# A change to a kernel

A Trainium2 kernel in raw Bass. Each change is traced through the code before it is run; then its result is given, and at the end why.

## The inputs

From the reference program:

~~~python
D_MODEL = 1024
BATCH = 1
SEQ = 512
DEPTH = 1
N_META = 16
CHUNK = 128
ROPE_BASE = 10000.0
EPS = 1e-6
MLA_HEADS = 8
MLA_Q_LORA = 384
MLA_KV_LORA = 256
MLA_NOPE = 64
MLA_ROPE = 32
MLA_V = 64
MLA_QK = MLA_NOPE + MLA_ROPE
RET_HEADS = 8
RET_DK = 64
RET_DV = 128
PEER_HEADS = 8
PEER_NKEYS = 128
PEER_EXPERTS = PEER_NKEYS * PEER_NKEYS
PEER_DQ = 128
PEER_TOPK = 16
PEER_BLOCK = 256
IN_SIZES = (MLA_Q_LORA, MLA_KV_LORA, MLA_ROPE, RET_HEADS * RET_DK, RET_HEADS * RET_DK,
            RET_HEADS * RET_DV, RET_HEADS * RET_DV, D_MODEL, D_MODEL)
IN_WIDTH = sum(IN_SIZES)
GLA_HEADS = 4
GLA_DK = 64
GLA_DV = 128
GLA_GATE_RANK = 16
GLA_GATE_TAU = 16.0
GLA_CHUNK = 64
GLA_QK = GLA_HEADS * GLA_DK
GLA_V = GLA_HEADS * GLA_DV
ATTN_HEADS = 8
ATTN_HEAD_DIM = 64
ATTN_DIM = ATTN_HEADS * ATTN_HEAD_DIM
DILATED_PAIRS = ((128, 1), (512, 4), (2048, 16))
ATTN_BLOCK = 128
MIX_WIDTH = GLA_V + ATTN_DIM
IN_WIDTH_2 = sum(IN_SPLITS)
D_FF = 2816
CONV_WIDTH = 3
N_MOD = 6
def setup_inputs(seed=0):
    out = dict(first_inputs(seed))
    for name, value in second_inputs(seed + 1).items():
        if name != "x":
            out[name + "_2"] = value
    return out
def setup_inputs(seed=0):
    import zlib
    import numpy as np
    out = dict(_drawn_inputs(seed))
    spreads = {}
    factors = {'g_q_lora': 7.537,
     'g_kv_lora': 6.575,
     'g_qk_q': 7.953,
     'g_qk_k': 7.256,
     'g_ret_gn': 3.468,
     'norm1_g_2': 8.0,
     'gla_b_gate_2': 8.0,
     'gla_norm_g_2': 8.0,
     'q_norm_g_2': 8.0,
     'k_norm_g_2': 8.0,
     'norm2_g_2': 8.0,
     'conv_b_2': 8.0}
    for name, (base, spread) in spreads.items():
        noise = np.random.default_rng([zlib.crc32(name.encode()), seed]).standard_normal(out[name].shape)
        drawn = base * np.exp(spread * noise) if base else spread * noise
        out[name] = __import__('jax').numpy.asarray(drawn.astype(out[name].dtype))
    for name, factor in factors.items():
        out[name] = (out[name] * factor).astype(out[name].dtype)
    return out
~~~

## The kernel

This version passes the check below. Parts that the changes do not touch are left out, as marked.

~~~python
from contextlib import ExitStack
import numpy as np
import concourse.bass as bass
from concourse import mybir
from concourse.alu_op_type import AluOpType as ALU
ACT = mybir.ActivationFunctionType
AX = mybir.AxisListType
F32 = mybir.dt.float32
F32R = mybir.dt.float32r
U32 = mybir.dt.uint32
P = 128
D = 1024
KD = D // P
# ... lines 14 to 19 left out
BANK = 512
# ... lines 21 to 23 left out
PEER_H, NKEYS, TOPK = 8, 128, 16
PICKS = PEER_H * TOPK
HALF = SEQ // 2
# ... lines 27 to 29 left out
NF = DFF // P
# ... lines 31 to 55 left out
    mult = (delta <= 128).astype(int) + (delta % 4 == 0) + (delta % 16 == 0)
# ... lines 57 to 212 left out
def project(nc, name, hs, jobs):
    RAW, CUT, AHEAD = 8, 8, 3
    with Phase(nc, name) as ph:
# ... lines 216 to 245 left out
        def _(pe):
            for u, (i, k) in enumerate(units):
# ... lines 248 to 251 left out
                for j, dst in enumerate(outs[i]):
# ... lines 253 to 255 left out
                    first, last = k == 0, k == KD - 1
                    if out[0] == "tok":
                        rows, col, _ = dst
                        bank = acc[0:rows, o % 8, 0:n]
                        pe.matmul(bank, hs[:, 0, k, col:col + rows], hi[:, 0:n], start=first, stop=False)
                        pe.matmul(bank, hs[:, 0, k, col:col + rows], lo[:, 0:n], start=False, stop=False)
                        ins = pe.matmul(bank, hs[:, 1, k, col:col + rows], hi[:, 0:n], start=False, stop=last)
                    else:
                        c = slice(j * P, min((j + 1) * P, n))
                        bank = acc[0:c.stop - c.start, o % 8, :]
                        pe.matmul(bank, hi[:, c], hs[:, 0, k, 0:SEQ], start=first, stop=False)
                        pe.matmul(bank, hi[:, c], hs[:, 1, k, 0:SEQ], start=False, stop=False)
                        ins = pe.matmul(bank, lo[:, c], hs[:, 0, k, 0:SEQ], start=False, stop=last)
                    if last:
# ... lines 270 to 307 left out
def out_project(nc, name, actT, w_dram, kchunks, resid, gate=None, out_dram=None):
    R = 2
    steps = kchunks // R
    with Phase(nc, name) as ph:
# ... lines 312 to 321 left out
        def _(sp):
            def load(r, i):
                sp.dma_start(raw[:, r, :], w_dram[bass.ds((i * R + r) * P, P), :]).then_inc(landed[r], 16)
            for r in range(R):
                load(r, 0)
            with sp.Fori(1, steps) as i:
# ... lines 328 to 336 left out
        def _(act):
            def split(r, i, first=False):
                act.wait_ge(landed[r], (i + 1) * 16)
                if not first:
                    act.wait_ge(used, (i - 1) * R + r + 1)
                act.activation(acut[:, r, 0:1, :], actT[:, bass.ds(i * R + r, 1), :], ACT.Copy)
                act.activation(wcut[:, r, 0, :], raw[:, r, :], ACT.Copy).then_inc(hi_made, 1)
            for r in range(R):
                split(r, 0, first=True)
            with act.Fori(1, steps) as i:
# ... lines 347 to 349 left out
        def _(pe):
            def chunk(r, i, first=False, last=False):
                pe.wait_ge(lo_made, i * R + r + 1)
                for t in range(NT):
                    rows = slice(t * P, (t + 1) * P)
                    for h in range(2):
                        cols = slice(h * BANK, (h + 1) * BANK)
                        bank = acc[:, 2 * t + h, :]
                        pe.matmul(bank, acut[:, r, 0, rows], wcut[:, r, 0, cols], start=first, stop=False)
                        pe.matmul(bank, acut[:, r, 0, rows], wcut[:, r, 1, cols], start=False, stop=False)
                        ins = pe.matmul(bank, acut[:, r, 1, rows], wcut[:, r, 0, cols], start=False, stop=last)
                        if last:
                            ins.then_inc(done, 1)
                if not last:
                    ins.then_inc(used, 1)
            for r in range(R):
                chunk(r, 0, first=(r == 0))
            with pe.Fori(1, steps - 1) as i:
                for r in range(R):
                    chunk(r, i)
            for r in range(R):
                chunk(r, steps - 1, last=(r == R - 1))
        @block.vector
        def _(dve):
            with dve.Fori(0, steps) as i:
                for r in range(R):
                    dve.wait_ge(hi_made, i * R + r + 1)
                    dve.tensor_tensor(acut[:, r, 1:2, :], actT[:, bass.ds(i * R + r, 1), :], acut[:, r, 0:1, :].bitcast(F32), ALU.subtract)
# ... lines 378 to 388 left out
def attention(nc, name, consts, qT, kT, v, vmeta, table_dram, meta, scale, oT):
# ... lines 390 to 393 left out
    with Phase(nc, name) as ph:
# ... lines 395 to 402 left out
        S = ph.ps("S", [P, 2, 2 * BANK])
# ... lines 404 to 415 left out
        def _(pe):
            def score(u):
                h, n = units[u]
                L = meta + (n + 1) * P
# ... lines 420 to 422 left out
                first = min(L, BANK)
                ins = pe.matmul(S[:, u % 2, 0:first], q, kT(h)[:, 0:first], start=True, stop=True)
# ... lines 425 to 462 left out
        def _(dve):
            def bias(u):
                h, n = units[u]
                L = meta + (n + 1) * P
# ... lines 467 to 472 left out
            def norm(u):
                h, n = units[u]
                L = meta + (n + 1) * P
# ... lines 476 to 493 left out
        def _(act):
            def expo(u):
                h, n = units[u]
                L = meta + (n + 1) * P
# ... lines 498 to 542 left out
        S = ph.ps("S", [P, 3, BANK])
# ... lines 544 to 900 left out
def peer_up(nc, consts, half, xs, wq_dram, u_dram, keys_dram, iota_dram, act_buf, picksT):
    ident = consts["ident"]
    C, KU = 2, KD // 2
    R = 2 * C
    Q = PEER_H // C
    steps = Q + NKEYS // C
# ... lines 907 to 916 left out
    with Phase(nc, f"up{half}") as ph:
# ... lines 918 to 942 left out
        S = ph.ps("S", [P, 4, BANK])
# ... lines 944 to 954 left out
        def _(sp):
            def load(r, i, src):
                ks = slice(KU * (r % 2), KU * (r % 2) + KU)
                sp.dma_start(raw[:, r], src[bass.ds(i * C + r // 2, 1), :, ks].rearrange("o p k e -> (o p) k e")).then_inc(landed[r], 16)
# ... lines 959 to 966 left out
            for lo, hi, pool in ((Q, POOL + 1, True), (POOL + 1, steps, False)):
                with sp.Fori(lo, hi) as i:
# ... lines 969 to 972 left out
        def _(act):
            def split(r, i, first=False):
                act.wait_ge(landed[r], (i + 1) * 16)
                if not first:
# ... lines 977 to 981 left out
            def gelu(b, c):
                act.wait_ge(used, 2 * (c + H) + 2)
                act.activation(act_buf[:, bass.ds(c, 1), :], acc[:, b:b + 1, 0:HALF], ACT.Gelu).then_inc(out, 1)
# ... lines 985 to 1001 left out
            def store(t):
                act.wait_ge(turned, t + 1)
                ins = act.activation(picksT[:, :, t * P:(t + 1) * P], T[:, 0:3 * P].rearrange("p (j t) -> p j t", j=3), ACT.Copy)
                ins.then_inc(stored, 1)
            for r in range(R):
                split(r, 0, first=True)
# ... lines 1008 to 1018 left out
            last = Q + 1
            for at, serve, t in sorted([(COPY[t], copy_scores, t) for t in range(TILES)] + [(EXP[t], exponent, t) for t in range(TILES)] +
                                       [(STORE[t], store, t) for t in range(TILES)], key=lambda x: x[0]):
                with act.Fori(last, at + 1) as i:
                    step(i)
                serve(t)
                last = at + 1
            with act.Fori(last, steps) as i:
# ... lines 1027 to 1029 left out
        def _(pool):
            with pool.Fori(0, POOL) as i:
# ... lines 1032 to 1035 left out
        def _(dve):
# ... lines 1037 to 1091 left out
            with dve.Fori(POOL, steps) as i:
# ... lines 1093 to 1096 left out
        def _(pe):
            def unit(r, i, pool, first=False):
                wait_lo(pe, i, r, pool)
                if r % 2 == 0 and not first:
# ... lines 1101 to 1120 left out
                pe.wait_ge(picked, t + 1)
                if t >= 1:
                    pe.wait_ge(stored, t)
                for i in range(3):
                    ins = pe.transpose(T[:, i * P:(i + 1) * P], picks[:, i, :], ident[:])
                ins.then_inc(turned, 1)
            for r in range(R):
                unit(r, 0, True, first=True)
            last = 1
            for at, serve, t in sorted([(SCORE[t], score, t) for t in range(TILES)] + [(TURN[t], turn, t) for t in range(TILES)], key=lambda x: x[0]):
                with pe.Fori(last, at + 1) as i:
                    for r in range(R):
                        unit(r, i, True)
                serve(t)
                last = at + 1
            for lo, hi, pool in ((last, POOL, True), (POOL, steps, False)):
                with pe.Fori(lo, hi) as i:
                    for r in range(R):
                        unit(r, i, pool)
def peer_gate(nc, half, iota_dram, picksT, act_buf):
    G = 4
    steps = HALF // (2 * G)
    e2T, e1T, gateT = (picksT[:, j, :] for j in range(3))
    with Phase(nc, f"gate{half}") as ph:
        scalars = ph.sb("scalars", [P, 2, 2, G // 2])
        iota = ph.sb("iota", [P, P])
        minus = ph.sb("minus", [P, HALF])
        square = ph.sb("square", [P, 2, G // 2, P])
        hot1 = ph.sb("hot1", [P, 2, G, P])
        hot2 = ph.sb("hot2", [P, 2, G, P])
        acc = ph.ps("acc", [P, 2, BANK])
        names = ("loaded", "negated", "squared", "built_dve", "built_act", "fetched", "built_pool", "done", "out")
        loaded, negated, squared, built_dve, built_act, fetched, built_pool, done, out = (ph.sem(n) for n in names)
        block = ph.block()
        @block.sync
        def _(sp):
            sp.dma_start(iota[:], iota_dram).then_inc(loaded, 16)
        @block.vector
        def _(dve):
            def hots(r, i):
                t = (i * 2 + r) * G
                dve.tensor_tensor(hot2[:, r], bc(iota[:], 1, G), bc(e2T[:, bass.ds(t, G)], 2, P), ALU.is_equal).then_inc(built_dve, 1)
            def weigh(r, i):
                a = act_buf[:, :, bass.ds((i * 2 + r) * G, G)]
                dve.tensor_tensor(a, acc[:, r, :].rearrange("p (g e) -> p e g", g=G), a, ALU.mult).then_inc(out, 1)
            dve.tensor_scalar(minus[:], gateT[:], -1.0, None, ALU.mult).then_inc(negated, 1)
            dve.wait_ge(loaded, 16)
            hots(0, 0)
            with dve.Fori(0, steps - 1) as i:
                hots(1, i)
                dve.wait_ge(done, 2 * i + 1)
                weigh(0, i)
                hots(0, i + 1)
                dve.wait_ge(done, 2 * i + 2)
                weigh(1, i)
            hots(1, steps - 1)
            dve.wait_ge(done, 2 * steps - 1)
            weigh(0, steps - 1)
            dve.wait_ge(done, 2 * steps)
            weigh(1, steps - 1)
        @block.scalar
        def _(act):
            def hots(r, i, first=False):
                if not first:
                    act.wait_ge(done, 2 * i + r - 1)
                for g in range(G // 2):
                    t = (i * 2 + r) * G + G // 2 + g
                    ins = act.activation(square[:, r, g, :], iota[:], ACT.Square, bias=e1T[:, bass.ds(t, 1)], scale=-1.0)
                ins.then_inc(squared, 1)
                act.wait_ge(squared, 2 * i + r + 1)
                for g in range(G // 2):
                    t = (i * 2 + r) * G + G // 2 + g
                    ins = act.activation(hot1[:, r, G // 2 + g, :], square[:, r, g, :], ACT.Relu, bias=gateT[:, bass.ds(t, 1)], scale=minus[:, bass.ds(t, 1)])
                ins.then_inc(built_act, 1)
            act.wait_ge(loaded, 16)
            act.wait_ge(negated, 1)
            hots(0, 0, first=True)
            hots(1, 0, first=True)
            with act.Fori(1, steps) as i:
                hots(0, i)
# ... lines 1201 to 1221 stand in the diff
                n = 2 * i + r + 1
                pe.wait_ge(built_dve, n)
                pe.wait_ge(built_act, n)
                pe.wait_ge(built_pool, n)
                for g in range(G):
                    ins = pe.matmul(acc[:, r, g * P:(g + 1) * P], hot1[:, r, g, :], hot2[:, r, g, :], start=True, stop=True)
                ins.then_inc(done, 1)
            products(0, 0)
            products(1, 0)
            with pe.Fori(1, steps) as i:
                for r in range(2):
                    pe.wait_ge(out, 2 * i + r - 1)
                    products(r, i)
def peer_down(nc, half, v_dram, act_buf, resid, c_dram, w_dram, mod):
    C = 2
    R = 2 * C
    steps = NKEYS // C
    SUMS = 3 * KD
    with Phase(nc, f"down{half}") as ph:
        raw = ph.sb("raw", [P, R, BANK])
        vcut = ph.sb("vcut", [P, R, 2, BANK], F32R)
        acut = ph.sb("acut", [P, C, 2, HALF], F32R)
        cond = ph.sb("cond", [P, D])
        ada = ph.sb("ada", [P, D])
        junk = ph.sb("junk", [P, D])
        total = ph.sb("total", [P, 1])
        Y = ph.ps("Y", [P, 4, BANK])
        landed = [ph.sem(f"landed{r}") for r in range(R)]
        names = ("hi_made", "lo_made", "used", "added", "c_loaded", "c_active", "ada_loaded", "summed", "noted")
        hi_made, lo_made, used, added, c_loaded, c_active, ada_loaded, summed, noted = (ph.sem(n) for n in names)
        block = ph.block()
        @block.sync
        def _(sp):
            def load(r, i):
                h = r % 2
                sp.dma_start(raw[:, r:r + 1, :], v_dram[:, bass.ds(i * C + r // 2, 1), h * BANK:(h + 1) * BANK]).then_inc(landed[r], 16)
            def step(i):
                for r in range(R):
                    sp.wait_ge(lo_made, (i - 1) * R + r + 1)
                    load(r, i)
            for r in range(R):
                load(r, 0)
            sp.dma_start(cond[:], c_dram.partition_broadcast(P)).then_inc(c_loaded, 16)
            sp.dma_start(ada[:], w_dram[half * SUMS * P:(half * SUMS + 1) * P, :]).then_inc(ada_loaded, 16)
            step(1)
            with sp.Fori(1, SUMS) as j:
                step(2 * j)
                sp.wait_ge(summed, j)
                sp.dma_start(ada[:], w_dram[bass.ds((half * SUMS + j) * P, P), :]).then_inc(ada_loaded, 16)
                step(2 * j + 1)
            with sp.Fori(2 * SUMS, steps) as i:
                step(i)
        @block.scalar
        def _(act):
            def split(r, i, first=False):
                b = r // 2
                if r % 2 == 0:
                    if not first:
                        act.wait_ge(used, (i - 1) * R + r + 2)
                    act.activation(acut[:, b, 0:1, :], act_buf[:, bass.ds(i * C + b, 1), :], ACT.Copy)
                act.wait_ge(landed[r], (i + 1) * 16)
                act.activation(vcut[:, r, 0, :], raw[:, r, :], ACT.Copy).then_inc(hi_made, 1)
            for r in range(R):
                split(r, 0, first=True)
            act.wait_ge(c_loaded, 16)
            act.activation(cond[:], cond[:], ACT.Silu).then_inc(c_active, 1)
            with act.Fori(1, steps) as i:
                for r in range(R):
                    split(r, i)
        @block.vector
        def _(dve):
            def step(i):
                for r in range(R):
                    b = r // 2
                    dve.wait_ge(hi_made, i * R + r + 1)
                    if r % 2 == 0:
                        dve.tensor_tensor(acut[:, b, 1:2, :], act_buf[:, bass.ds(i * C + b, 1), :], acut[:, b, 0:1, :].bitcast(F32), ALU.subtract)
                    dve.tensor_tensor(vcut[:, r, 1, :], raw[:, r, :], vcut[:, r, 0, :].bitcast(F32), ALU.subtract).then_inc(lo_made, 1)
            step(0)
            dve.wait_ge(c_active, 1)
            with dve.Fori(0, SUMS) as j:
# ... lines 1303 to 1307 left out
                dve.tensor_copy(mod[:, bass.ds(half * SUMS + j, 1)], total[:]).then_inc(noted, 1)
                dve.wait_ge(noted, j + 1)
            with dve.Fori(2 * SUMS + 1, steps) as i:
# ... lines 1311 to 1317 left out
        def _(pe):
            def unit(r, i, first=False, last=False):
                h, b = r % 2, r // 2
                pe.wait_ge(lo_made, i * R + r + 1)
                for t in range(2):
                    bank, rows = Y[:, 2 * t + h, :], slice(t * P, (t + 1) * P)
                    pe.matmul(bank, acut[:, b, 0, rows], vcut[:, r, 0, :], start=first, stop=False)
                    pe.matmul(bank, acut[:, b, 0, rows], vcut[:, r, 1, :], start=False, stop=False)
                    ins = pe.matmul(bank, acut[:, b, 1, rows], vcut[:, r, 0, :], start=False, stop=last)
                ins.then_inc(used, 1)
            for r in range(R):
                unit(r, 0, first=(r < 2))
            with pe.Fori(1, steps - 1) as i:
                for r in range(R):
                    unit(r, i)
            for r in range(R):
                unit(r, steps - 1, last=(r >= 2))
def peer(nc, consts, resid, mod, d):
    for half in range(2):
        with Phase(nc, f"peer{half}") as ph:
            picksT = ph.sb("picksT", [P, 3, HALF])
            with Phase(nc, f"experts{half}") as ph2:
# ... lines 1340 to 1342 left out
                peer_up(nc, consts, half, xs, d["w_peer_q"], d["peer_u"], d["peer_keys"], d["c_iota"], act_buf, picksT)
                peer_gate(nc, half, d["c_iota"], picksT, act_buf)
# ... lines 1345 to 1479 left out
def gla(nc, consts, qkT, v, lowT, grT, d, mixT):
    ident = consts["ident"]
    H, C = GLA_H, GLA_CHUNK
# ... lines 1483 to 1508 left out
        S = ph.ps("S", [P, 2, BANK])
# ... lines 1510 to 1678 left out
def ffn_up(nc, hs, w_dram, cw_dram, cb_dram, gT):
    R = 2
    steps = NF // R
    with Phase(nc, "ffn") as ph:
# ... lines 1683 to 1694 left out
        def _(sp):
            def load(r, i):
                sp.dma_start(raw[:, r], w_dram[bass.ds(i * R + r, 1)].rearrange("o p g k n -> (o p) g k n")).then_inc(landed[r], 16)
# ... lines 1698 to 1701 left out
            with sp.Fori(1, steps) as i:
# ... lines 1703 to 1706 left out
        def _(pe):
# ... lines 1708 to 1718 left out
            with pe.Fori(1, steps) as i:
# ... lines 1720 to 1723 left out
        def _(act):
            def split(r, i, first=False):
                act.wait_ge(landed[r], (i + 1) * 16)
                if not first:
                    act.wait_ge(done, (i - 1) * R + r + 1)
                act.activation(cut[:, r, 0], raw[:, r], ACT.Copy).then_inc(hi_made, 1)
            def chunk(r, i, first=False):
                c = i * R + r
                if not first:
                    act.wait_ge(out, c - R + 1)
                act.wait_ge(done, c + 1)
                for g in range(2):
                    ins = act.activation(u[:, r, g, :], acc[:, 2 * r + g, :], ACT.Identity, bias=cb[:, bass.ds(c * 2 + g, 1)],
                                         scale=cw[:, bass.ds(c * 6 + g * 3 + 2, 1)])
# ... lines 1738 to 1740 left out
            split(0, 0, first=True)
            split(1, 0, first=True)
            act.wait_ge(loaded, 32)
            for r in range(R):
                split(r, 1)
                chunk(r, 0, first=True)
            with act.Fori(1, steps - 1) as i:
# ... lines 1748 to 1750 left out
            for r in range(R):
                chunk(r, steps - 1)
        @block.vector
        def _(dve):
# ... lines 1755 to 1757 left out
            def chunk(r, i):
                c = i * R + r
                dve.wait_ge(biased, c + 1)
                for j, s in ((1, tap1), (0, conved)):
                    lag = 2 - j
                    for g in range(2):
                        ins = dve.scalar_tensor_tensor(u[:, r, g, lag:], acc[:, 2 * r + g, 0:SEQ - lag], cw[:, bass.ds(c * 6 + g * 3 + j, 1)],
# ... lines 1765 to 1770 left out
                dve.tensor_tensor(gT[:, bass.ds(c, 1), :], sl[:, r:r + 1, :], u[:, r, 1:2, :], ALU.mult).then_inc(out, 1)
# ... lines 1772 to 1774 left out
            with dve.Fori(0, steps - 1) as i:
# ... lines 1776 to 1778 left out
            for r in range(R):
                chunk(r, steps - 1)
# ... lines 1781 to 1886 left out
~~~

## The check

Each version is built for the chip and then run in the instruction-level simulator with its race detector on. The run must end, and the outputs must be finite and agree with the reference within bounds. A version can fail by a data race, a semaphore race, a deadlock, NaN or inf, wrong values, a read of memory that it has not written, or a refusal by the build. The simulator fills memory that was never written with NaN and refuses most reads of bytes that still belong to an earlier tile.

## Change 1, to the kernel above

~~~diff
--- before.py
+++ after.py
@@ -1201,21 +1201,28 @@
                 hots(1, i)
         @block.gpsimd
         def _(pool):
-            def hots(r, i, first=False):
+            def fetch(r, i):
+                pool.tensor_copy(scalars[:, r], picksT[:, 1:3, bass.ds((i * 2 + r) * G, G // 2)]).then_inc(fetched, 1)
+            def hots(r, i, first=False, last=False):
                 if not first:
                     pool.wait_ge(done, 2 * i + r - 1)
-                t = (i * 2 + r) * G
-                pool.tensor_copy(scalars[:, r], picksT[:, 1:3, bass.ds(t, G // 2)]).then_inc(fetched, 1)
                 pool.wait_ge(fetched, 2 * i + r + 1)
+                if not last:
+                    if not (first and r == 0):
+                        pool.wait_ge(built_pool, 2 * i + r)
+                    fetch(1 - r, i + r)
                 for g in range(G // 2):
                     ins = pool.tensor_scalar(hot1[:, r, g, :], iota[:], scalars[:, r, 0, g:g + 1], scalars[:, r, 1, g:g + 1], ALU.is_equal, ALU.mult)
                 ins.then_inc(built_pool, 1)
             pool.wait_ge(loaded, 16)
+            fetch(0, 0)
             hots(0, 0, first=True)
             hots(1, 0, first=True)
-            with pool.Fori(1, steps) as i:
+            with pool.Fori(1, steps - 1) as i:
                 hots(0, i)
                 hots(1, i)
+            hots(0, steps - 1)
+            hots(1, steps - 1, last=True)
         @block.tensor
         def _(pe):
             def products(r, i):
~~~

### Trace

1. The diff has one hunk, in the gpsimd body of `peer_gate`.
 - A new `fetch(r, i)` holds the old `tensor_copy` into `scalars[:, r]` from `picksT[:, 1:3, ...]`, with `fetched` +1.
 - `hots` loses its inline copy and `t`, and gains the parameter `last`. After the `fetched` wait it issues a wait on `built_pool` and `fetch(1 - r, i + r)`.
 - A prologue `fetch(0, 0)` is added after the `loaded` wait.
 - The loop becomes `pool.Fori(1, steps - 1)`, and two tail calls use `steps - 1`.
 - Touched: `scalars`, `fetched`, `built_pool`. No PSUM bank is touched, and no shape changes.

2. Numbers used below: SEQ is 512, so HALF = 256, G = 4 and steps = 256 // 8 = 32. Unit n = 2i + r runs 0..63. Slot r of `scalars` ([P, 2, 2, 2] fp32) is 4 values, 16 bytes per partition, so the two slots are disjoint.

3. Does every unit get fetched exactly once, into its own slot?
 - `fetch(0, 0)` gives unit 0.
 - `hots(0, i)` calls `fetch(1, i)`, which is unit 2i + 1.
 - `hots(1, i)` calls `fetch(0, i + 1)`, which is unit 2i + 2.
 - For i = 0 this yields units 1 and 2. For i = 15 it yields 31 and 32. For i = 30, the last loop trip, it yields 61 and 62.
 - The tail `hots(0, 31)` yields unit 63, and `hots(1, 31, last=True)` yields none.
 The total is 64 fetches for 64 units. Slot and parity agree, since unit n + 1 goes to slot 1 - r and is consumed by `hots(1 - r, ...)`.

4. Are the source indices in bounds? The largest is unit 63: `(31 * 2 + 1) * 4` = 252, width 2, ending at 254 of 256. Pool still builds tokens t and t + 1 of each group of four, while scalar builds `G // 2 + g`. For the old unit n the start was `(i * 2 + r) * G` and it is the same now. The copied view [P, 2, 2] matches `scalars[:, r]`.

5. Does the read of `scalars[:, r]` follow its own fetch? Unit n waits `fetched >= 2 * i + r + 1` = n + 1.
 - Unit 0: only `fetch(0, 0)` has been issued, so the value 1 means that copy is complete.
 - Unit 1: `fetch(1, 0)` was issued inside unit 0, and the wait is for 2.
 - Unit 2: `fetch(0, 1)` was issued inside unit 1, and the wait is for 3.
 - Unit 33 (i = 16, r = 1): the wait is for 34 and fetches 0..33 have been issued.
 - Unit 63: the wait is for 64 and all 64 have been issued.
 At each wait exactly n + 1 increments have been issued, all by Pool, and the next fetch comes after the wait. No later increment can stand in for an earlier one, so the wait has one meaning. It sits in front of both `tensor_scalar` instructions of the unit, which closes the read-after-write.

6. Can a prefetch overwrite a slot that is still being read? Formerly `done >= n - 1` preceded the copy into slot r. Now unit n writes slot 1 - r, last read by unit n - 1, whose products need not be finished. The guard is `pool.wait_ge(built_pool, 2 * i + r)`, which is `built_pool >= n`.
 - Unit 0: the guard is skipped. It writes slot 1, which nobody has read, so nothing is needed.
 - Unit 1: waits for 1, the completion of unit 0's second `tensor_scalar`, then writes slot 0.
 - Unit 2 (`hots(0, 1)`): waits for 2, then writes slot 1, read by unit 1.
 - Unit 32: waits for 32, then writes slot 1, read by unit 31.
 - Unit 62: waits for 62, then writes slot 1 with unit 63's values.
 The guard counts exactly the units issued before it.

7. The increment of `built_pool` sits on the second `tensor_scalar` only (g = 1). Could the first still be reading? The Trainium skill (GPSIMD Engine Reference) says each core starts its share of instruction N + 1 when it finishes its share of N, and that completion is signalled when all eight cores are done. So completion of g = 1 on all cores implies that every core has finished g = 0. The wait therefore covers both readers.

8. The fetch for unit n + 1 and unit n's `tensor_scalar` are now neighbours with no wait between them. They touch slots 1 - r and r. The fetch reads `picksT` and writes 16 bytes of the other slot; the compute reads `iota` and slot r, and writes `hot1[:, r, 0:2]`. There is no common written byte, so the overlap is harmless.

9. Is `hot1` still protected? `pool.wait_ge(done, 2 * i + r - 1)` remains first in `hots` for all non-first units. Unit 2 waits 1 (unit 0's products), unit 31 waits 30 and unit 63 waits 62, each naming unit n - 2, the last reader of slot r. The tail calls take `first=False`, so they hold it: `hots(0, 31)` waits 61. Scalar's half is `hot1[:, r, 2:4]`, so the two producers remain apart.

10. Could the new self-wait hang?
 - `built_pool >= n` needs only Pool's earlier unit n - 1, already issued ahead of it, whose own waits have passed.
 - `done >= n - 1` needs PE's unit n - 2, which wants `built_pool >= n - 1`, also already issued, and the vector and scalar halves, unchanged.
 - For units 2 onward PE also waits `out >= n - 1`, that is, vector's `weigh` of unit n - 2, which follows `done`.
 - No chain returns to a later Pool instruction.
 `built_pool` ends at 64, so PE's final `n` = 2 * 31 + 1 + 1 = 64 is met.

11. Does a second waiter on `built_pool` disturb PE? Both waits are monotone ge tests, and neither clears or decrements. Only Pool increments it. PE's threshold n + 1 still means all Pool units through n are complete.

12. Who writes the bytes that the prologue fetch reads? `picksT` is filled by `store` in `peer_up`, called before `peer_gate`, and nothing printed in this phase writes it. The old first copy also stood after `pool.wait_ge(loaded, 16)`, and `fetch(0, 0)` stands there too. `iota` is likewise read only after that wait. How a phase boundary synchronises is in lines left out, but the diff moves no access across one.

13. Legality: the copy is SBUF to SBUF fp32 on Pool, the same instruction as before, and `tensor_scalar` is untouched. No Pool operand is in PSUM. Loop indices such as `i + 1` inside `(i * 2 + r) * G` have the form that vector's `hots(0, i + 1)` already takes, and the tail uses plain integers.

14. Weighing: every unit is fetched once, waited for at the right count, and guarded against overwriting, and the loop trips cover units 0..63. The riskiest new access is the prefetch write to `scalars[:, 1 - r]` beside the previous unit's reads; it is closed by `pool.wait_ge(built_pool, 2 * i + r)`. No fault was found, and the version is expected to pass.

Verdict before the run: it passes the check (chance of passing: 96 in 100).

### Result

The version passed the check.

## Why change 1 passed

A near version failed with a data race:

~~~text
RaceCondition: Single-core race (core 0)
WRITE(gate0_scalars) without proper synchronization with prior op READ(gate0_scalars) which is Pool instruction #197, but this WRITE is only synchronized with Pool instructions through #195.
Prior Instruction I-7315 :  PL TensorScalarPtr out=[dt.float32@gate0_hot1_set:[[1024, 128], [1, 128]]] in=[dt.float32@gate0_iota_set:[[128, 128], [1, 128]], dt.float32@gate0_scalars_set:[[8, 128], [1, 1]], dt.float32@gate0_scalars_set+2:[[8, 128], [1, 1]]] op0=AluOpType.is_equal reverse0=False op1=AluOpType.mult reverse1=False apply_transpose=False is_tensor_scalar_addr=False is_scalar_tensor_tensor=False is_tensor_tensor_scan=False negate_second_output=False 
[cut]
~~~

From that version to this one:

~~~diff
--- before.py
+++ after.py
@@ -1209,4 +1209,6 @@
                 pool.wait_ge(fetched, 2 * i + r + 1)
                 if not last:
+                    if not (first and r == 0):
+                        pool.wait_ge(built_pool, 2 * i + r)
                     fetch(1 - r, i + r)
                 for g in range(G // 2):
~~~

The weak place is the prefetch. `fetch(1 - r, i + r)` in unit n writes the slot of `scalars` that unit n - 1 read, where the old copy came after `pool.wait_ge(done, 2 * i + r - 1)` and wrote the slot of unit n - 2. That `done` wait, and the `fetched` wait, do not cover unit n - 1's `tensor_scalar` reads: unit n's own fetch was issued in unit n - 1 ahead of them. `pool.wait_ge(built_pool, 2 * i + r)` does, since `built_pool` is incremented on unit n - 1's second `tensor_scalar`.

The near version lacks exactly that wait and its `if`. Its message names a READ of `gate0_scalars` by Pool instruction #197, a `TensorScalarPtr` with scalars at offsets 0 and +2 and output at the start of `gate0_hot1_set`: slot 0, g = 0. The write is therefore a `fetch(0, ...)` issued from `hots(1, ...)`, likely `fetch(0, 1)` in `hots(1, 0)`. Being "only synchronized with Pool instructions through #195" fits a `fetched` wait that ends before the reads; which instruction #195 is, is not printed.

The rule, from the message, is that Pool program order alone does not order a write after an earlier Pool read.

The trace in hindsight. The forecast was right. Step 6 decided it: the guard is `built_pool >= n`, met only when unit n - 1's last read has completed, with values 1, 2, 32 and 62 that recount correctly. Step 7 closes the g = 0 reader, which is the one the near version's message names. Step 5's `fetched` counts, step 9's `done` counts and step 10's final 64 also recount. Step 12 rested on left-out lines for how a phase boundary synchronises; the pass settles that for the checker, not for the chip (not run).

To carry over. When a copy on GpSimd is moved one unit ahead into a two-slot buffer, find which unit last read the slot it now writes, and check for a semaphore wait on that unit's last reader, even when reader and writer share the queue.
